# A change to a kernel

A Trainium2 kernel in Tile. Each change is traced through the code before it is run; then its result is given, and at the end why.

## The inputs

From the reference program:

~~~python
D_MODEL = 1024
BATCH = 1
SEQ = 256
DEPTH = 2
N_HEADS = 16
HEAD_DIM = D_MODEL // N_HEADS
Q_BLOCK = 128
MOBA_BLOCK = 256
MOBA_TOPK = 3
N_BUCKETS = 32
MAX_DISTANCE = 128
D_FF = 2816
N_EXPERTS = 8
TOP_K = 2
D_FF_EXPERT = 3584
N_DENSE = (DEPTH + 1) // 2
N_MOE = DEPTH // 2
RMS_EPS = 1e-6
NEG_BIG = -1e30
kernel_name = 'hybrid_stickbreak_moba_moe_block'
_drawn_inputs = setup_inputs
def setup_inputs(seed: int = 0) -> dict:
    key = jax.random.key(seed)
    ks = jax.random.split(key, 14)
    nrm = lambda k, shape, fan_in: jax.random.normal(k, shape, jnp.float32) * fan_in ** -0.5
    x = jax.random.normal(ks[0], (BATCH, SEQ, D_MODEL), jnp.float32)
    w_qkv = nrm(ks[1], (DEPTH, D_MODEL, 3 * D_MODEL), D_MODEL)
    w_o = nrm(ks[2], (DEPTH, D_MODEL, D_MODEL), D_MODEL)
    mixer_norm = 1.0 + 0.02 * jax.random.normal(ks[3], (DEPTH, D_MODEL), jnp.float32)
    ffn_norm = 1.0 + 0.02 * jax.random.normal(ks[4], (DEPTH, D_MODEL), jnp.float32)
    rel_bias = 0.5 * jax.random.normal(ks[5], (N_BUCKETS, N_HEADS), jnp.float32)
    w1 = nrm(ks[6], (N_DENSE, D_MODEL, D_FF), D_MODEL)
    w3 = nrm(ks[7], (N_DENSE, D_MODEL, D_FF), D_MODEL)
    w2 = nrm(ks[8], (N_DENSE, D_FF, D_MODEL), D_FF)
    router = nrm(ks[9], (N_MOE, D_MODEL, N_EXPERTS), D_MODEL)
    e_w1 = nrm(ks[10], (N_MOE, N_EXPERTS, D_MODEL, D_FF_EXPERT), D_MODEL)
    e_w3 = nrm(ks[11], (N_MOE, N_EXPERTS, D_MODEL, D_FF_EXPERT), D_MODEL)
    e_w2 = nrm(ks[12], (N_MOE, N_EXPERTS, D_FF_EXPERT, D_MODEL), D_FF_EXPERT)
    final_norm = 1.0 + 0.02 * jax.random.normal(ks[13], (D_MODEL,), jnp.float32)
    return {'x': x, 'w_qkv': w_qkv, 'w_o': w_o, 'mixer_norm': mixer_norm,
            'ffn_norm': ffn_norm, 'rel_bias': rel_bias, 'w1': w1, 'w3': w3, 'w2': w2,
            'router': router, 'e_w1': e_w1, 'e_w3': e_w3, 'e_w2': e_w2,
            'final_norm': final_norm}
def setup_inputs(seed=0):
    import zlib
    import numpy as np
    out = dict(_drawn_inputs(seed))
    spreads = {}
    factors = {}
    for name, (base, spread) in spreads.items():
        noise = np.random.default_rng([zlib.crc32(name.encode()), seed]).standard_normal(out[name].shape)
        drawn = base * np.exp(spread * noise) if base else spread * noise
        out[name] = __import__('jax').numpy.asarray(drawn.astype(out[name].dtype))
    for name, factor in factors.items():
        out[name] = (out[name] * factor).astype(out[name].dtype)
    return out
~~~

## The kernel

This version passes the check below. Parts that the changes do not touch are left out, as marked.

~~~python
import math
from contextlib import ExitStack
import concourse.bass as bass
import concourse.tile as tile
from concourse import mybir
from concourse.bass import ds
from concourse._compat import with_exitstack
F32 = mybir.dt.float32
F32R = mybir.dt.float32r
BF16 = mybir.dt.bfloat16
AF = mybir.ActivationFunctionType
ALU = mybir.AluOpType
PSUM = bass.MemoryType.PSUM
P = 128
D = 1024
S = 256
NB = S // P
NC = D // P
NH = 16
DH = 64
DFF = 2816
NE = 8
DFE = 3584
FC = 512
EPS = 1e-6
BIG = 1e30
N_BUCKETS = 32
MAX_DISTANCE = 128
RING = 9
RING2 = 5
GRAN = 2048
HALF = GRAN // 2
NV = 384
@with_exitstack
def block_kernel(ctx: ExitStack, tc: tile.TileContext, x, w_qkv, w_o, mixer_norm, ffn_norm,
                 rel_bias, w1, w3, w2, router, e_w1, e_w3, e_w2, final_norm, onehot, out):
    nc = tc.nc
    nc.scalar.preload_act_table_set("natural_log_exp_and_others")
    const = ctx.enter_context(tc.tile_pool(name="const", bufs=1))
    ring = ctx.enter_context(tc.tile_pool(name="ring", bufs=RING))
    split = ctx.enter_context(tc.tile_pool(name="split", bufs=4))
    act = ctx.enter_context(tc.tile_pool(name="act", bufs=1))
    gp = ctx.enter_context(tc.tile_pool(name="gp", bufs=1))
    small = ctx.enter_context(tc.tile_pool(name="small", bufs=2))
    psp = ctx.enter_context(tc.tile_pool(name="psp", bufs=1, space=PSUM))
    dramp = ctx.enter_context(tc.tile_pool(name="dramp", bufs=1, space=bass.MemoryType.DRAM))
    bank = [psp.tile([P, FC], F32, name=f"bank{i}") for i in range(8)]
    jobs = []
    def cols(w, f0, fn, nk=4):
        v = w.rearrange("(c p) f -> p c f", p=P)
        for c in range(0, NC, nk):
            jobs.append((v[:, c:c + nk, f0:f0 + fn], nk, fn))
    def rows(w, f0, fn):
        v = w[f0:f0 + fn].rearrange("(p j) d -> p j d", p=P)
        for j in range(0, fn // P, 2):
            jobs.append((v[:, j:j + 2], 2, D))
    def orows(w, r0):
        v = w[r0:r0 + 512].rearrange("(c p) d -> p c d", p=P)
        for j in range(0, 4, 2):
            jobs.append((v[:, j:j + 2], 2, D))
    fcs = [(0, DFF % FC)] + [(f, FC) for f in range(DFF % FC, DFF, FC)]
    ecs = [(f, min(FC, DFE - f)) for f in range(0, DFE, FC)]
    for layer in range(2):
        for g in range(2):
            for part in range(3):
# ... lines 66 to 87 left out
    def behind(*pairs):
        for a, b in pairs:
            if b is not None:
                tc.add_manual_dep(a.ins, b.ins.name,
                                  mybir.DependencyInfo(mybir.DependencyClass.NoSync,
                                                       mybir.DependencyReason.DATA),
                                  reason="issue order")
    held = [None, None]
    loaded, n_loaded, n_used = [], [0], [0]
    more = []
    def load_next():
        i = n_loaded[0]
        if i >= len(jobs):
            return
        src, nk, fn = jobs[i]
        if more and (i - more[1]) % (RING + RING2) < RING2:
            t = more[0].tile([P, GRAN], F32, name="raw2")
        else:
            t = ring.tile([P, GRAN], F32, name="raw")
        nc.sync.dma_start(t[:, :nk * fn].rearrange("p (c f) -> p c f", f=fn), src)
        loaded.append(t)
        n_loaded[0] += 1
    def stream(n, g=None, hold=(None, None), free=2):
        got = taken = 0
        while got < n:
            ahead = RING + (RING2 if more else 0)
            while n_loaded[0] < min(n_used[0] + ahead, len(jobs)):
                load_next()
            t = loaded[n_used[0]]
            _, nk, fn = jobs[n_used[0]]
            n_used[0] += 1
            k = min(nk, HALF // fn)
            for c0 in range(0, nk, k):
                wh = split.tile([P, HALF], F32R, name="wh")
                wl = split.tile([P, HALF], F32R, name="wl")
                m = k * fn
                src = t[:, c0 * fn:c0 * fn + m]
                if g is None:
                    i0 = nc.scalar.activation(wh[:, :m], src, AF.Copy)
                    i1 = nc.vector.tensor_sub(wl[:, :m], src, wh[:, :m].bitcast(F32))
                    behind((i0, held[0]), (i1, held[1]))
                else:
                    for c in range(k):
                        cs = slice(c * fn, (c + 1) * fn)
                        gc = gcol[:, g, got + c0 + c:got + c0 + c + 1]
                        i0 = nc.scalar.activation(wh[:, cs], src[:, cs], AF.Copy, scale=gc)
                        i1 = nc.vector.scalar_tensor_tensor(
                            wl[:, cs], src[:, cs], gc, wh[:, cs].bitcast(F32), op0=ALU.mult,
                            op1=ALU.subtract)
                        if taken >= free:
                            behind((i0, hold[0]), (i1, hold[1]))
                taken += 1
                for c in range(k):
                    yield wh[:, c * fn:(c + 1) * fn], wl[:, c * fn:(c + 1) * fn]
            got += nk
        assert got == n
    def mm3(ps, s, m, start, stop):
        i0 = nc.tensor.matmul(ps, s[0], m[0], start=start, stop=False)
        nc.tensor.matmul(ps, s[0], m[1], start=False, stop=False)
        i1 = nc.tensor.matmul(ps, s[1], m[0], start=False, stop=stop)
        return i0, i1
    def split_out(src, h, l):
        return (nc.scalar.activation(h, src, AF.Copy),
                nc.vector.tensor_sub(l, src, h.bitcast(F32)))
    ht = [act.tile([P, D], F32, name=f"h{b}") for b in range(NB)]
    layer0 = ExitStack()
    op0 = layer0.enter_context(tc.tile_pool(name="op0", bufs=2))
    grow = op0.tile([4 * NC, P], F32, name="grow", bufs=1)
    nc.scalar.dma_start(grow[:2 * NC], mixer_norm.rearrange("l (c p) -> (l c) p", p=P))
    nc.scalar.dma_start(grow[2 * NC:], ffn_norm.rearrange("l (c p) -> (l c) p", p=P))
    for b in range(NB):
        nc.sync.dma_start(ht[b], x[0, b * P:(b + 1) * P])
        load_next()
    ident = const.tile([P, P], F32, name="ident")
    nc.gpsimd.memset(ident, 0.0)
    nc.gpsimd.affine_select(out=ident, in_=ident, compare_op=ALU.not_equal, fill=1.0, base=0,
                            pattern=[[-1, P]], channel_multiplier=1)
    nc.tensor.transpose(bank[7][:, :4 * NC], grow, ident[:4 * NC, :4 * NC])
    gcol = const.tile([P, 4, NC], F32, name="gcol")
    nc.vector.tensor_copy(gcol.rearrange("p n c -> p (n c)"), bank[7][:, :4 * NC])
    def gain(src, late):
        g = gp.tile([P, D], F32, name="g")
        behind((nc.gpsimd.dma_start(g, src.partition_broadcast(P)), late))
        return g
    mhalf = const.tile([P, 1], F32, name="mhalf")
    nc.gpsimd.memset(mhalf, -0.5)
    ones = const.tile([P, P], F32, name="ones")
    nc.gpsimd.memset(ones, 1.0)
    stri = const.tile([P, P], F32, name="stri")
    nc.gpsimd.memset(stri, 1.0)
    nc.gpsimd.affine_select(out=stri, in_=stri, compare_op=ALU.is_gt, fill=0.0, base=0,
                            pattern=[[1, P]], channel_multiplier=-1)
    iota = const.tile([P, P], F32, name="iota")
    nc.gpsimd.iota(iota, pattern=[[1, P]], base=1, channel_multiplier=0,
                   allow_small_or_imprecise_dtypes=True)
    before = const.tile([P, NE, NE], F32, name="before")
    nc.gpsimd.memset(before, 1.0)
    nc.gpsimd.affine_select(out=before, in_=before, compare_op=ALU.is_gt, fill=0.0, base=0,
                            pattern=[[1, NE], [-1, NE]], channel_multiplier=0)
    rv_d = dramp.tile([NH, P, NV], F32, name="rv_d")
    rb = op0.tile([N_BUCKETS, NH], F32, name="rb", bufs=1)
    nc.gpsimd.dma_start(rb, rel_bias)
    oh = op0.tile([N_BUCKETS, S], F32, name="oh", bufs=1)
    nc.gpsimd.dma_start(oh, onehot)
    nc.tensor.matmul(bank[7][:NH, :S], rb, oh, start=True, stop=True)
    rv = op0.tile([NH, NV], F32, name="rv", bufs=1)
    nc.gpsimd.memset(rv[:, S:], BIG)
    nc.vector.tensor_scalar(rv[:, :S], bank[7][:NH, :S], -1.0, None, op0=ALU.mult)
    def bias_tile(pool, h0, n):
        t = pool.tile([P, n, S], F32, name="bias")
        src = bass.AP(tensor=rv_d.tensor, offset=rv_d.offset + h0 * P * NV + P - 1,
                      ap=[[NV - 1, P], [P * NV, n], [1, S]])
        nc.gpsimd.dma_start(t, src)
        return t
    hn = [act.tile([P, D], F32, name=f"hn{b}") for b in range(NB)]
    xh = [act.tile([P, NC, P], F32R, name=f"xh{b}") for b in range(NB)]
    xl = [act.tile([P, NC, P], F32R, name=f"xl{b}") for b in range(NB)]
    rms = [[const.tile([P, 1], F32, name=f"rms{n}{b}") for b in range(NB)] for n in range(4)]
    powers = []
    def rnorm(b, n):
        ss = small.tile([P, 1], F32, name="ss")
        tmp = xl[b].rearrange("p c t -> p (c t)") if n == 3 else hn[b]
        i0 = nc.scalar.activation(tmp, ht[b], AF.Square, accum_out=ss)
        ms = small.tile([P, 1], F32, name="ms")
        nc.vector.tensor_scalar(ms, ss, 1.0 / D, EPS, op0=ALU.mult, op1=ALU.add)
        powers.append(nc.gpsimd.tensor_tensor(rms[n][b], ms, mhalf, op=ALU.pow))
        return i0
    def turn(b, i):
        ps = bank[3 + 2 * b + i]
        for c in range(4):
            nc.tensor.transpose(ps[:, c * P:(c + 1) * P],
                                ht[b][:, (4 * i + c) * P:(4 * i + c + 1) * P], ident)
        return ps
    def norm_t(b, n):
        for i in range(2):
            i0, i1 = split_out(turn(b, i),
                               xh[b][:, 4 * i:4 * i + 4].rearrange("p c t -> p (c t)"),
                               xl[b][:, 4 * i:4 * i + 4].rearrange("p c t -> p (c t)"))
        behind((rnorm(b, n), i0))
        return i0, i1
    def xs(b, c):
        return xh[b][:, c], xl[b][:, c]
    def attention(layer, op, oh_t, ol_t, hold, bias, mid, then):
        pools = ExitStack()
        wp = pools.enter_context(tc.tile_pool(name=f"wp{layer}", bufs=2))
        rs = rms[layer]
        qs = -0.125 if layer else 0.125
        acc = [[bank[0], bank[1]], [bank[2], bank[7]]]
        qT, kT, vv = {}, {}, {}
        if not layer:
            identb = wp.tile([P, P], BF16, name="identb", bufs=1)
            nc.vector.tensor_copy(identb, ident)
            maskb = wp.tile([P, P], BF16, name="maskb", bufs=1)
            nc.gpsimd.memset(maskb, 0.0)
            nc.gpsimd.affine_select(out=maskb, in_=maskb, compare_op=ALU.is_gt, fill=-BIG, base=0,
                                    pattern=[[1, P]], channel_multiplier=-1)
            tri = wp.tile([P, P], F32, name="tri", bufs=1)
            nc.gpsimd.memset(tri, -1.0)
            nc.gpsimd.affine_select(out=tri, in_=tri, compare_op=ALU.is_ge, fill=0.0, base=0,
                                    pattern=[[-1, P]], channel_multiplier=1)
            ntri = wp.tile([P, P], F32R, name="ntri", bufs=1)
            nc.vector.tensor_copy(ntri, tri)
            nones = wp.tile([P, P], F32R, name="nones", bufs=1)
            nc.vector.tensor_scalar(nones, ones, -1.0, None, op0=ALU.mult)
        def project(g, part, banks=(0, 1)):
            if part == 2:
                t = wp.tile([P, NB, FC], F32, name="v")
                vv[g] = t
            else:
                t = wp.tile([P, 4, S], F32, name="qT" if part == 0 else "kT")
# ... lines 258 to 273 left out
            nat = [op.tile([P, FC], F32, name="nat") for _ in range(NB)]
# ... lines 275 to 285 left out
        def next_bank(n):
            if not layer:
                return bank[(3, 4, 5, 7)[n % 4] if n < 8 else (3, 4, 5)[(n - 8) % 3]]
            rot[0] += 1
            return bank[(3, 4, 5)[rot[0] % 3]]
        def split_head(n):
            g, j = divmod(n, 8)
            return g, j, j // 2, DH * (j % 2)
        def values(n, wT):
            g, j, pr, o = split_head(n)
            ops = bank[6]
            for kb in range(2):
                nc.tensor.matmul(ops[o:o + DH, kb * P:S], vv[g][:, kb, j * DH:(j + 1) * DH],
                                 wT[:, kb * S:kb * P + S], start=kb == 0, stop=kb == 1)
            if j % 2:
                split_out(ops[:, :S], oh_t[:, g * 4 + pr], ol_t[:, g * 4 + pr])
        def stick(n):
# ... lines 303 to 312 left out
            t = wp.tile([P, 3 * P], F32, name="t", bufs=3)
# ... lines 314 to 317 left out
            sh = wp.tile([P, 3 * P], F32R, name="sh", bufs=2)
            sl = wp.tile([P, 3 * P], F32R, name="sl", bufs=2)
# ... lines 320 to 326 left out
            wT = wp.tile([P, 3 * P], F32, name="wT", bufs=2)
# ... lines 328 to 330 left out
        def soft(n):
# ... lines 332 to 338 left out
            s = wp.tile([P, 3 * P], F32, name="t", bufs=3)
            mn = small.tile([P, 2], F32, name="mn", bufs=4)
            sm = small.tile([P, 2], F32, name="sm", bufs=4)
            rs = small.tile([P, 2], F32, name="rsm", bufs=4)
# ... lines 343 to 356 left out
            wT = wp.tile([P, 3 * P], F32, name="wT", bufs=2)
# ... lines 358 to 360 left out
        def w_out(g):
            def part(b, i, w):
                pr = g * 4 + i
                first = None
                for half in range(2):
                    i0, i1 = mm3(acc[b][half],
                        (oh_t[:, pr, b * P:(b + 1) * P], ol_t[:, pr, b * P:(b + 1) * P]),
                        tuple(a[:, half * FC:(half + 1) * FC] for a in w), pr == 0, pr == NC - 1)
                    first = first or i0
                return first, i1
# ... lines 371 to 383 left out
            for b in range(NB):
# ... lines 385 to 389 left out
                for half in range(2):
                    hs = slice(half * FC, (half + 1) * FC)
                    nc.vector.tensor_add(ht[b][:, hs], ht[b][:, hs], acc[b][half])
                then(b)
        def chain(*gens):
            for x in gens:
                yield from x()
        for _ in chain(lambda: project(0, 0), lambda: project(0, 1)):
            pass
        fill0 = chain(lambda: project(0, 2), lambda: project(1, 0), lambda: project(1, 1),
                      lambda: project(1, 2))
        fill1 = w_out(0)
        fill2 = w_out(1)
        def pump(f, n):
            for _ in range(n):
                next(f, None)
        head = soft if layer else stick
        running = {}
        for s in range(NH + 3):
            f, n = (fill0, 7 if s < 8 else 4) if s < 11 else (fill1, 2) if s < 15 else (fill2, 1)
            if s < NH:
                running[s] = head(s)
                next(running[s])
            pump(f, n // 2)
# ... lines 414 to 418 left out
        pools.close()
        mid()
        for _ in fill2:
            pass
    def gate_mul(t, p1, p3, n, rs=None):
        if rs is None:
            nc.scalar.activation(t[:, :n], p1[:, :n], AF.Silu)
            nc.vector.tensor_mul(t[:, :n], t[:, :n], p3[:, :n])
        else:
            nc.scalar.activation(t[:, :n], p1[:, :n], AF.Silu, scale=rs)
            nc.vector.scalar_tensor_tensor(t[:, :n], p3[:, :n], rs, t[:, :n], op0=ALU.mult,
                                           op1=ALU.mult)
        return t
    def hid_t(t, n, ps, a, c):
        k = n // P
        tv = t[:, :n].rearrange("p (f j) -> p j f", j=k)
        for j in range(k):
            nc.tensor.transpose(ps[:, j * P:(j + 1) * P], tv[:, j], ident)
        split_out(ps[:, :n], a[:, :n], c[:, :n])
        return [(a[:, j * P:(j + 1) * P], c[:, j * P:(j + 1) * P]) for j in range(k)]
    def down(ps, hT, j, w, start, stop):
        for half in range(2):
            mm3(ps[half], hT[j], tuple(a[:, half * FC:(half + 1) * FC] for a in w),
                start and j == 0, stop and j == len(hT) - 1)
    def dense_ffn(pool, hold, then):
        y = [[bank[0], bank[1]], [bank[2], bank[7]]]
        pend = None
        last = len(fcs) - 1
        for i, (f0, n) in enumerate(fcs):
            if i == 0:
                for k in range(2):
                    ws = list(stream(NC, 2, hold[0]) if k == 0 else stream(NC, 2, hold[1], 0))
                    for b in range(NB):
                        for c, w in enumerate(ws):
                            mm3(bank[3 + k + 2 * b][:, :n], xs(b, c), w, c == 0, c == NC - 1)
            else:
                for k in range(2):
                    for c, w in enumerate(stream(NC, 2)):
                        for b in range(NB):
                            mm3(bank[3 + k + 2 * b][:, :n], xs(b, c), w, c == 0, c == NC - 1)
            hid = [gate_mul(pool.tile([P, FC], F32, name="hid"), bank[3 + 2 * b], bank[4 + 2 * b],
                            n, rms[2][b]) for b in range(NB)]
            hT = [hid_t(hid[b], n, bank[3 + 2 * b] if i else y[b][0], pool.tile([P, FC], F32R, name="hth"),
                        pool.tile([P, FC], F32R, name="htl")) for b in range(NB)]
            if pend is not None:
                for j, w in enumerate(stream(len(pend[0]))):
                    for b in range(NB):
                        down(y[b], pend[b], j, w, i == 1, False)
            pend = hT
        ws = list(stream(len(pend[0])))
        for b in range(NB):
            for j, w in enumerate(ws):
                down(y[b], pend[b], j, w, False, True)
            for half in range(2):
                hs = slice(half * FC, (half + 1) * FC)
                nc.vector.tensor_add(ht[b][:, hs], ht[b][:, hs], y[b][half])
            then(b)
    hold = [norm_t(b, 0) for b in range(NB)]
    def heads_out(pool):
        return [pool.tile([P, NC, S], F32R, name=n, bufs=1) for n in ("oh_t", "ol_t")]
    attention(0, op0, *heads_out(op0), hold, None, lambda: None,
              lambda b: hold.append(norm_t(b, 2)))
    hold = hold[2:]
    nc.gpsimd.dma_start(rv_d, rv.unsqueeze(1).to_broadcast([NH, P, NV]))
    layer0.close()
    with tc.tile_pool(name="fp", bufs=4) as fp:
        dense_ffn(fp, hold, lambda b: hold.append(norm_t(b, 1)))
    g = gain(ffn_norm[1], powers[-1])
    mp = ctx.enter_context(tc.tile_pool(name="mp", bufs=1))
    rt = mp.tile([P, NC, NE], F32, name="rt")
    nc.gpsimd.dma_start(rt, router[0].rearrange("(c p) e -> p c e", p=P))
    nc.vector.tensor_mul(rt, rt, gcol[:, 3].unsqueeze(2).to_broadcast([P, NC, NE]))
    lg = mp.tile([P, NB, NE], F32, name="lg")
    rank = mp.tile([P, NB, NE], F32, name="rank")
    sel = mp.tile([P, NB, NE], F32, name="sel")
    slot = mp.tile([P, NB, NE], F32, name="slot")
    def route(b):
        lps = bank[0][:, b * NE:(b + 1) * NE]
        for i in range(2):
            ps = turn(b, i)
            xt = hn[b][:, i * FC:(i + 1) * FC]
            if i:
                nc.vector.tensor_copy(xt, ps)
            else:
                i0 = nc.scalar.activation(xt, ps, AF.Copy)
            for c in range(4):
                nc.tensor.matmul(lps, xt[:, c * P:(c + 1) * P], rt[:, 4 * i + c],
                                 start=c + i == 0, stop=c == 3 and i == 1)
        behind((rnorm(b, 3), i0))
        nc.vector.tensor_copy(lg[:, b], lps)
        oth = lg[:, b].unsqueeze(1).to_broadcast([P, NE, NE])
        own = lg[:, b].unsqueeze(2).to_broadcast([P, NE, NE])
        gt = mp.tile([P, NE, NE], F32, name=f"gt{b}")
        eq = mp.tile([P, NE, NE], F32, name=f"eq{b}")
        nc.vector.tensor_tensor(eq, oth, own, op=ALU.is_equal)
        nc.vector.tensor_mul(eq, eq, before)
        nc.vector.tensor_tensor(gt, oth, own, op=ALU.is_gt)
        nc.vector.tensor_add(gt, gt, eq)
        nc.vector.tensor_reduce(rank[:, b], gt, axis=mybir.AxisListType.X, op=ALU.add)
        nc.vector.tensor_scalar(sel[:, b], rank[:, b], 2.0, None, op0=ALU.is_lt)
        pps = bank[4 if b == 0 else 6][:, :NE]
        if b:
            nc.tensor.matmul(pps, ones, sel[:, 0], start=True, stop=False)
        i1 = nc.tensor.matmul(pps, stri, sel[:, b], start=b == 0, stop=True)
        nc.vector.scalar_tensor_tensor(slot[:, b], pps, 1.0, sel[:, b], op0=ALU.add,
                                            op1=ALU.mult)
        for half in range(2):
            hs = slice(half * FC, (half + 1) * FC)
            i0 = nc.scalar.activation(hn[b][:, hs], ht[b][:, hs], AF.Copy, scale=rms[3][b])
            nc.gpsimd.tensor_mul(hn[b][:, hs], hn[b][:, hs], g[:, hs])
        held[0] = i0
        counted.append(i1)
    counted = []
    tiles = {}
    def bias(pool, n):
        if n % 2 == 0:
            tiles[n // 2] = bias_tile(pool, n, 2)
        return tiles[n // 2][:, n % 2]
    def more_ring():
        more.extend([ctx.enter_context(tc.tile_pool(name="ring2", bufs=RING2)), n_loaded[0]])
        while n_loaded[0] < n_used[0] + RING + RING2:
            load_next()
    op = ctx.enter_context(tc.tile_pool(name="op1", bufs=2))
    oh_t, ol_t = heads_out(op)
    attention(1, op, oh_t, ol_t, hold[2:], bias, more_ring, route)
    ep = ctx.enter_context(tc.tile_pool(name="ep", bufs=2))
    sp = [t.rearrange("p c t -> p (c t)") for t in (oh_t, ol_t)]
    hts = [[sp[1][:, (2 * i + j) * FC:(2 * i + j + 1) * FC] for j in range(2)] for i in range(2)]
    ys = [sp[0][:, i * FC:(i + 1) * FC] for i in range(2)]
    pts = [sp[0][:, D + i * S:D + (i + 1) * S].rearrange("p (b t) -> p b t", t=P)
           for i in range(2)]
    top = mp.tile([P, 2, NB, NE], F32, name="top")
    tv = mp.tile([P, 2, NB], F32, name="tv")
    isk = mp.tile([P, 2, NB, NE], F32, name="isk")
    ex = mp.tile([P, 3, NB], F32, name="ex")
    gate = mp.tile([P, NB, NE], F32, name="gate")
    def gates():
        for i in range(2):
            behind((nc.vector.tensor_scalar(isk[:, i], rank, float(i), None, op0=ALU.is_equal),
                    held[1]))
            for b in range(NB):
                nc.vector.scalar_tensor_tensor(top[:, i, b], lg[:, b], rms[3][b], isk[:, i, b],
                                               op0=ALU.mult, op1=ALU.mult)
            nc.vector.tensor_reduce(tv[:, i], top[:, i], axis=mybir.AxisListType.X, op=ALU.add)
        nc.vector.tensor_sub(ex[:, 0], tv[:, 1], tv[:, 0])
        nc.scalar.activation(ex[:, 0], ex[:, 0], AF.Exp)
        nc.vector.tensor_scalar(ex[:, 1], ex[:, 0], 1.0, None, op0=ALU.add)
        nc.vector.reciprocal(ex[:, 1], ex[:, 1])
        nc.vector.tensor_mul(ex[:, 2], ex[:, 0], ex[:, 1])
        for b in range(NB):
            nc.vector.tensor_scalar(gate[:, b], isk[:, 0, b], ex[:, 1, b:b + 1], None,
                                    op0=ALU.mult)
            nc.vector.scalar_tensor_tensor(gate[:, b], isk[:, 1, b], ex[:, 2, b:b + 1],
                                           gate[:, b], op0=ALU.mult, op1=ALU.add)
    def gather(e, banks, later=None):
        eh, el = xh[e % 2], xl[e % 2]
        pe = ep.tile([P, NB, P], F32, name="pe")
        for b in range(NB):
            i1 = nc.vector.tensor_scalar(pe[:, b], iota, slot[:, b, e:e + 1], None,
                                         op0=ALU.is_equal)
        if e == 0:
            held[1] = i1
        for i in range(2):
            ps = bank[banks[i]]
            for b in range(NB):
                for c in range(4):
                    cc = 4 * i + c
                    i0 = nc.tensor.matmul(ps[:, c * P:(c + 1) * P],
                                          hn[b][:, cc * P:(cc + 1) * P], pe[:, b],
                                          start=b == 0 and c == 0, stop=b == NB - 1 and c == 3,
                                          skip_group_check=True)
                    if e or i or c > 1:
                        behind((i0, later))
            split_out(ps, eh[:, 4 * i:4 * i + 4].rearrange("p c t -> p (c t)"),
                      el[:, 4 * i:4 * i + 4].rearrange("p c t -> p (c t)"))
        return eh, el, pe
    def slots(e, pe):
        ps = bank[2]
        pt = pts[e % 2]
        gs = ep.tile([P, 1], F32, name="gs")
        for b in range(NB):
            nc.tensor.transpose(ps[:, b * P:(b + 1) * P], pe[:, b], ident)
        for b in range(NB):
            nc.tensor.matmul(ps[:, S:S + 1], pe[:, b], gate[:, b, e:e + 1],
                             start=b == 0, stop=b == NB - 1, skip_group_check=True)
        nc.scalar.activation(pt.rearrange("p b t -> p (b t)"), ps[:, :S], AF.Copy)
        nc.scalar.activation(gs, ps[:, S:S + 1], AF.Copy)
        return pt, gs
    y = [bank[0], bank[1]]
    def split_y(half, gs):
        yh, yl = ys
        nc.scalar.activation(yh, y[half], AF.Copy, scale=gs)
        nc.vector.scalar_tensor_tensor(yl, y[half], gs, yh.bitcast(F32), op0=ALU.mult,
                                       op1=ALU.subtract)
        return yh, yl
    def scatter(pt, gs, halves=(0, 1)):
        n = 0
        for half in halves:
            hs = slice(half * FC, (half + 1) * FC)
            yh, yl = split_y(half, gs)
            for b in range(NB):
                ps = bank[7] if n % 2 else bank[2]
                n += 1
                nc.tensor.matmul(ps, pt[:, b], yl, start=True, stop=False)
                nc.tensor.matmul(ps, pt[:, b], yh, start=False, stop=True)
                nc.vector.tensor_add(ht[b][:, hs], ht[b][:, hs], ps)
    pend, done = None, None
    eh, el, pe = gather(0, (3, 4), counted[1])
    nxt = None
    k = 0
    most_v = None
    pos2 = mp.tile([P, NB, NE], F32, name="pos2")
    for e in range(NE):
        if e:
            eh, el, pe = nxt
        for i, (f0, n) in enumerate(ecs):
            b1, b3 = (5, 6) if k % 2 == 0 else (3, 4)
            k += 1
            if e == 0 and i == 1:
                held[:] = None, None
            for bk in (b1, b3):
                for c, w in enumerate(stream(NC)):
                    _, last = mm3(bank[bk], (eh[:, c], el[:, c]), w, c == 0, c == NC - 1)
                if pend is not None and bk == b1:
                    hT = hid_t(pend[1], FC, bank[pend[2]], *hts[k % 2])
            t = gate_mul(op.tile([P, FC], F32, name="nat"), bank[b1], bank[b3], n)
            if pend is not None:
                for j, w in enumerate(stream(4)):
                    down(y, hT, j, w, pend[0] == 0, pend[0] == len(ecs) - 1)
            pend = (i, t, b1)
            if i == 0:
                if done is not None:
                    scatter(*done)
                else:
                    gates()
                    g_fin = gain(final_norm, powers[-1])
                    cps = bank[2]
                    for b in range(NB):
                        nc.tensor.matmul(cps[:, :NE], ones, sel[:, b], start=b == 0,
                                         stop=b == NB - 1)
                    most = mp.tile([P, 1], F32, name="most")
                    nc.vector.tensor_reduce(most, cps[:, :NE], axis=mybir.AxisListType.X,
                                            op=ALU.max)
                    most_i = mp.tile([P, 1], mybir.dt.int32, name="most_i")
                    nc.vector.tensor_copy(most_i, most)
                    nc.vector.tensor_scalar(pos2, slot, -float(P), None, op0=ALU.add)
                done = slots(e, pe)
            if i == 3 and e + 1 < NE:
                nxt = gather(e + 1, (2, 7), last)
    hT = hid_t(pend[1], FC, bank[pend[2]], *hts[(k + 1) % 2])
    most_v = nc.values_load(most_i[0:1, 0:1], min_val=0, max_val=S)
    def rest(e):
        pe = ep.tile([P, NB, P], F32, name="pe")
        gs = ep.tile([P, 1], F32, name="gs")
        scr = ring.tile([P, GRAN], F32, name="raw")
        scr2 = ring.tile([P, GRAN], F32, name="raw")
        xe = scr2[:, :D].rearrange("p (c t) -> p c t", t=P)
        pt = scr2[:, D:D + S].rearrange("p (b t) -> p b t", t=P)
        for b in range(NB):
            nc.vector.tensor_scalar(pe[:, b], iota, pos2[:, b, ds(e, 1)], None, op0=ALU.is_equal)
        for b in range(NB):
            nc.tensor.transpose(bank[2][:, b * P:(b + 1) * P], pe[:, b], ident)
        nc.vector.tensor_copy(pt.rearrange("p b t -> p (b t)"), bank[2][:, :S])
        ge = ep.tile([P, NB], F32, name="ge")
        nc.vector.tensor_copy(ge, gate[:, :, ds(e, 1)].rearrange("p b o -> p (b o)"))
        for b in range(NB):
            nc.tensor.matmul(bank[7][:, :1], pe[:, b], ge[:, b:b + 1], start=b == 0,
                             stop=b == NB - 1)
        nc.vector.tensor_copy(gs, bank[7][:, :1])
        for i in range(2):
            for c in range(4):
                cc = 4 * i + c
                for b in range(NB):
                    nc.tensor.matmul(bank[3 + i][:, c * P:(c + 1) * P],
                                     hn[b][:, cc * P:(cc + 1) * P], pe[:, b],
                                     start=b == 0 and c == 0, stop=b == NB - 1 and c == 3,
                                     skip_group_check=True)
            nc.vector.tensor_copy(xe[:, 4 * i:4 * i + 4].rearrange("p c t -> p (c t)"),
                                  bank[3 + i])
        for i, (f0, n) in enumerate(ecs):
            for w, ps in ((e_w1, bank[3]), (e_w3, bank[4])):
                wv = w[0][ds(e, 1)].rearrange("o (c p) f -> p (o c) f", p=P)
                for c in range(0, NC, 4):
                    t = ring.tile([P, GRAN], F32, name="raw")
# ... lines 703 to 714 left out
            for j in range(0, 4, 2):
                t = ring.tile([P, GRAN], F32, name="raw")
# ... lines 717 to 725 left out
        for half in range(2):
# ... lines 727 to 731 left out
    with tc.If(most_v > P):
        with tc.For_i(0, NE) as e:
            rest(e)
    ss = small.tile([P, NB, 2], F32, name="ss2")
    for half in range(2):
        hs = slice(half * FC, (half + 1) * FC)
        for j, w in enumerate(stream(4)):
            mm3(y[half], hT[j], w, False, j == 3)
        scatter(*done, (half,))
        for b in range(NB):
            nc.scalar.activation(hn[b][:, hs], ht[b][:, hs], AF.Square,
                                 accum_out=ss[:, b, half:half + 1])
    for b in range(NB):
        ms = small.tile([P, 1], F32, name="ms")
        nc.vector.tensor_scalar(ms, ss[:, b, 0:1], 1.0 / D, EPS, op0=ALU.mult, op1=ALU.add)
        nc.vector.scalar_tensor_tensor(ms, ss[:, b, 1:2], 1.0 / D, ms, op0=ALU.mult, op1=ALU.add)
        rs = small.tile([P, 1], F32, name="rs")
        nc.gpsimd.tensor_tensor(rs, ms, mhalf, op=ALU.pow)
        for half in range(2):
            hs = slice(half * FC, (half + 1) * FC)
            nc.vector.scalar_tensor_tensor(hn[b][:, hs], ht[b][:, hs], rs, g_fin[:, hs],
                                           op0=ALU.mult, op1=ALU.mult)
            nc.sync.dma_start(out[0, b * P:(b + 1) * P, hs], hn[b][:, hs])
_INS = ['x', 'w_qkv', 'w_o', 'mixer_norm', 'ffn_norm', 'rel_bias', 'w1', 'w3', 'w2', 'router',
        'e_w1', 'e_w3', 'e_w2', 'final_norm']
_OUTS = [((1, S, D), 'float32')]
def _bucket_onehot():
    import numpy as np
    dist = np.arange(S - 1, -1, -1)
    exact = N_BUCKETS // 2
    nf = np.maximum(dist, 1).astype(np.float32)
    large = exact + (np.log(nf / np.float32(exact)) / np.float32(math.log(MAX_DISTANCE / exact))
                     * np.float32(N_BUCKETS - exact)).astype(np.int32)
    bucket = np.where(dist < exact, dist, np.minimum(large, N_BUCKETS - 1))
    return (np.arange(N_BUCKETS)[:, None] == bucket[None, :]).astype(np.float32)
def kernel(**inputs):
    import numpy as _np
# ... lines 769 to 775 left out
    for name, a in given:
        arrays[f"in_{name}_dram"] = a
        args.append(nc.dram_tensor(f"in_{name}_dram", a.shape, _mybir.dt.from_np(a.dtype), kind="ExternalInput").ap())
    for i, (shape, dtype) in enumerate(_OUTS):
        dt = _mybir.dt.from_np(_np.dtype(dtype))
        args.append(nc.dram_tensor(f"out_{i}_dram", shape, dt, kind="ExternalOutput").ap())
# ... lines 782 to 787 left out
~~~

## The check

Each version is built for the chip and then run in the instruction-level simulator with its race detector on. The run must end, and the outputs must be finite and agree with the reference within bounds. A version can fail by a data race, a semaphore race, a deadlock, NaN or inf, wrong values, a read of memory that it has not written, or a refusal by the build. The simulator fills memory that was never written with NaN and refuses most reads of bytes that still belong to an earlier tile. Tile gives a tile its slot at its first write; tiles of one tag take their slots in the order in which the code first writes them, while other ready work may be reordered; a deadlock over slots is found when the kernel is built. The race detector takes semaphore waits and drains, with what follows from them, as order. Queue order serves between TensorE's matmuls and transposes, except in the row-tile case below; on another engine it does not order a compute instruction's write after an earlier compute instruction's read, whatever the distance. It also counts as data races, when nothing orders them, two engines on one PSUM bank and 32-partition quadrant, reads included; two matmuls from different row tiles of one tiling mode into one bank and quadrant; and two Pool instructions in which different Q7 cores both read or both write the same 16 partitions, the cores being counted from each operand's start partition. A wait on an engine's compute instruction covers its earlier compute instructions. Most reads of SBUF or PSUM bytes last written under another tensor's name are refused, padding included.

## Change 1, to the kernel above

~~~diff
--- before.py
+++ after.py
@@ -27,7 +27,7 @@
 N_BUCKETS = 32
 MAX_DISTANCE = 128
 RING = 9
-RING2 = 5
+RING2 = 6
 GRAN = 2048
 HALF = GRAN // 2
 NV = 384
@@ -40,7 +40,6 @@
     ring = ctx.enter_context(tc.tile_pool(name="ring", bufs=RING))
     split = ctx.enter_context(tc.tile_pool(name="split", bufs=4))
     act = ctx.enter_context(tc.tile_pool(name="act", bufs=1))
-    gp = ctx.enter_context(tc.tile_pool(name="gp", bufs=1))
     small = ctx.enter_context(tc.tile_pool(name="small", bufs=2))
     psp = ctx.enter_context(tc.tile_pool(name="psp", bufs=1, space=PSUM))
     dramp = ctx.enter_context(tc.tile_pool(name="dramp", bufs=1, space=bass.MemoryType.DRAM))
@@ -125,7 +124,8 @@
                 if g is None:
                     i0 = nc.scalar.activation(wh[:, :m], src, AF.Copy)
                     i1 = nc.vector.tensor_sub(wl[:, :m], src, wh[:, :m].bitcast(F32))
-                    behind((i0, held[0]), (i1, held[1]))
+                    if taken >= free:
+                        behind((i0, hold[0]), (i1, hold[1]))
                 else:
                     for c in range(k):
                         cs = slice(c * fn, (c + 1) * fn)
@@ -165,22 +165,18 @@
     nc.tensor.transpose(bank[7][:, :4 * NC], grow, ident[:4 * NC, :4 * NC])
     gcol = const.tile([P, 4, NC], F32, name="gcol")
     nc.vector.tensor_copy(gcol.rearrange("p n c -> p (n c)"), bank[7][:, :4 * NC])
-    def gain(src, late):
-        g = gp.tile([P, D], F32, name="g")
-        behind((nc.gpsimd.dma_start(g, src.partition_broadcast(P)), late))
-        return g
     mhalf = const.tile([P, 1], F32, name="mhalf")
     nc.gpsimd.memset(mhalf, -0.5)
-    ones = const.tile([P, P], F32, name="ones")
+    ones = const.tile([P, P], BF16, name="ones")
     nc.gpsimd.memset(ones, 1.0)
-    stri = const.tile([P, P], F32, name="stri")
+    stri = const.tile([P, P], BF16, name="stri")
     nc.gpsimd.memset(stri, 1.0)
     nc.gpsimd.affine_select(out=stri, in_=stri, compare_op=ALU.is_gt, fill=0.0, base=0,
                             pattern=[[1, P]], channel_multiplier=-1)
-    iota = const.tile([P, P], F32, name="iota")
+    iota = const.tile([P, P], BF16, name="iota")
     nc.gpsimd.iota(iota, pattern=[[1, P]], base=1, channel_multiplier=0,
                    allow_small_or_imprecise_dtypes=True)
-    before = const.tile([P, NE, NE], F32, name="before")
+    before = const.tile([P, NE, NE], BF16, name="before")
     nc.gpsimd.memset(before, 1.0)
     nc.gpsimd.affine_select(out=before, in_=before, compare_op=ALU.is_gt, fill=0.0, base=0,
                             pattern=[[1, NE], [-1, NE]], channel_multiplier=0)
@@ -203,14 +199,13 @@
     xh = [act.tile([P, NC, P], F32R, name=f"xh{b}") for b in range(NB)]
     xl = [act.tile([P, NC, P], F32R, name=f"xl{b}") for b in range(NB)]
     rms = [[const.tile([P, 1], F32, name=f"rms{n}{b}") for b in range(NB)] for n in range(4)]
-    powers = []
     def rnorm(b, n):
         ss = small.tile([P, 1], F32, name="ss")
         tmp = xl[b].rearrange("p c t -> p (c t)") if n == 3 else hn[b]
         i0 = nc.scalar.activation(tmp, ht[b], AF.Square, accum_out=ss)
         ms = small.tile([P, 1], F32, name="ms")
         nc.vector.tensor_scalar(ms, ss, 1.0 / D, EPS, op0=ALU.mult, op1=ALU.add)
-        powers.append(nc.gpsimd.tensor_tensor(rms[n][b], ms, mhalf, op=ALU.pow))
+        nc.gpsimd.tensor_tensor(rms[n][b], ms, mhalf, op=ALU.pow)
         return i0
     def turn(b, i):
         ps = bank[3 + 2 * b + i]
@@ -227,7 +222,7 @@
         return i0, i1
     def xs(b, c):
         return xh[b][:, c], xl[b][:, c]
-    def attention(layer, op, oh_t, ol_t, hold, bias, mid, then):
+    def attention(layer, op, oh_t, ol_t, hold, bias, late, mid, then):
         pools = ExitStack()
         wp = pools.enter_context(tc.tile_pool(name=f"wp{layer}", bufs=2))
         rs = rms[layer]
@@ -407,6 +402,8 @@
         running = {}
         for s in range(NH + 3):
             f, n = (fill0, 7 if s < 8 else 4) if s < 11 else (fill1, 2) if s < 15 else (fill2, 1)
+            if s == 12:
+                late()
             if s < NH:
                 running[s] = head(s)
                 next(running[s])
@@ -476,21 +473,20 @@
     hold = [norm_t(b, 0) for b in range(NB)]
     def heads_out(pool):
         return [pool.tile([P, NC, S], F32R, name=n, bufs=1) for n in ("oh_t", "ol_t")]
-    attention(0, op0, *heads_out(op0), hold, None, lambda: None,
+    attention(0, op0, *heads_out(op0), hold, None, lambda: None, lambda: None,
               lambda b: hold.append(norm_t(b, 2)))
     hold = hold[2:]
     nc.gpsimd.dma_start(rv_d, rv.unsqueeze(1).to_broadcast([NH, P, NV]))
     layer0.close()
     with tc.tile_pool(name="fp", bufs=4) as fp:
         dense_ffn(fp, hold, lambda b: hold.append(norm_t(b, 1)))
-    g = gain(ffn_norm[1], powers[-1])
     mp = ctx.enter_context(tc.tile_pool(name="mp", bufs=1))
     rt = mp.tile([P, NC, NE], F32, name="rt")
     nc.gpsimd.dma_start(rt, router[0].rearrange("(c p) e -> p c e", p=P))
     nc.vector.tensor_mul(rt, rt, gcol[:, 3].unsqueeze(2).to_broadcast([P, NC, NE]))
     lg = mp.tile([P, NB, NE], F32, name="lg")
     rank = mp.tile([P, NB, NE], F32, name="rank")
-    sel = mp.tile([P, NB, NE], F32, name="sel")
+    sel = mp.tile([P, NB, NE], BF16, name="sel")
     slot = mp.tile([P, NB, NE], F32, name="slot")
     def route(b):
         lps = bank[0][:, b * NE:(b + 1) * NE]
@@ -508,8 +504,8 @@
         nc.vector.tensor_copy(lg[:, b], lps)
         oth = lg[:, b].unsqueeze(1).to_broadcast([P, NE, NE])
         own = lg[:, b].unsqueeze(2).to_broadcast([P, NE, NE])
-        gt = mp.tile([P, NE, NE], F32, name=f"gt{b}")
-        eq = mp.tile([P, NE, NE], F32, name=f"eq{b}")
+        gt = mp.tile([P, NE, NE], BF16, name="gt")
+        eq = mp.tile([P, NE, NE], BF16, name="eq")
         nc.vector.tensor_tensor(eq, oth, own, op=ALU.is_equal)
         nc.vector.tensor_mul(eq, eq, before)
         nc.vector.tensor_tensor(gt, oth, own, op=ALU.is_gt)
@@ -525,10 +521,16 @@
         for half in range(2):
             hs = slice(half * FC, (half + 1) * FC)
             i0 = nc.scalar.activation(hn[b][:, hs], ht[b][:, hs], AF.Copy, scale=rms[3][b])
-            nc.gpsimd.tensor_mul(hn[b][:, hs], hn[b][:, hs], g[:, hs])
+            nc.gpsimd.tensor_mul(hn[b][:, hs], hn[b][:, hs], gains[half])
         held[0] = i0
         counted.append(i1)
-    counted = []
+    counted, gains = [], []
+    def load_gains():
+        for half in range(2):
+            t = op.tile([P, FC], F32, name="nat")
+            src = ffn_norm[1, half * FC:(half + 1) * FC]
+            nc.gpsimd.dma_start(t, src.partition_broadcast(P))
+            gains.append(t)
     tiles = {}
     def bias(pool, n):
         if n % 2 == 0:
@@ -540,11 +542,13 @@
             load_next()
     op = ctx.enter_context(tc.tile_pool(name="op1", bufs=2))
     oh_t, ol_t = heads_out(op)
-    attention(1, op, oh_t, ol_t, hold[2:], bias, more_ring, route)
+    attention(1, op, oh_t, ol_t, hold[2:], bias, load_gains, more_ring, route)
     ep = ctx.enter_context(tc.tile_pool(name="ep", bufs=2))
     sp = [t.rearrange("p c t -> p (c t)") for t in (oh_t, ol_t)]
     hts = [[sp[1][:, (2 * i + j) * FC:(2 * i + j + 1) * FC] for j in range(2)] for i in range(2)]
     ys = [sp[0][:, i * FC:(i + 1) * FC] for i in range(2)]
+    pes = [sp[0][:, D + (2 + i) * S:D + (3 + i) * S].rearrange("p (b t) -> p b t", t=P)
+           for i in range(2)]
     pts = [sp[0][:, D + i * S:D + (i + 1) * S].rearrange("p (b t) -> p b t", t=P)
            for i in range(2)]
     top = mp.tile([P, 2, NB, NE], F32, name="top")
@@ -572,7 +576,7 @@
                                            gate[:, b], op0=ALU.mult, op1=ALU.add)
     def gather(e, banks, later=None):
         eh, el = xh[e % 2], xl[e % 2]
-        pe = ep.tile([P, NB, P], F32, name="pe")
+        pe = pes[e % 2]
         for b in range(NB):
             i1 = nc.vector.tensor_scalar(pe[:, b], iota, slot[:, b, e:e + 1], None,
                                          op0=ALU.is_equal)
@@ -584,7 +588,7 @@
                 for c in range(4):
                     cc = 4 * i + c
                     i0 = nc.tensor.matmul(ps[:, c * P:(c + 1) * P],
-                                          hn[b][:, cc * P:(cc + 1) * P], pe[:, b],
+                                          hn[b][:, cc * P:(cc + 1) * P], pe[:, b].bitcast(F32),
                                           start=b == 0 and c == 0, stop=b == NB - 1 and c == 3,
                                           skip_group_check=True)
                     if e or i or c > 1:
@@ -597,9 +601,9 @@
         pt = pts[e % 2]
         gs = ep.tile([P, 1], F32, name="gs")
         for b in range(NB):
-            nc.tensor.transpose(ps[:, b * P:(b + 1) * P], pe[:, b], ident)
+            nc.tensor.transpose(ps[:, b * P:(b + 1) * P], pe[:, b].bitcast(F32), ident)
         for b in range(NB):
-            nc.tensor.matmul(ps[:, S:S + 1], pe[:, b], gate[:, b, e:e + 1],
+            nc.tensor.matmul(ps[:, S:S + 1], pe[:, b].bitcast(F32), gate[:, b, e:e + 1],
                              start=b == 0, stop=b == NB - 1, skip_group_check=True)
         nc.scalar.activation(pt.rearrange("p b t -> p (b t)"), ps[:, :S], AF.Copy)
         nc.scalar.activation(gs, ps[:, S:S + 1], AF.Copy)
@@ -622,6 +626,15 @@
                 nc.tensor.matmul(ps, pt[:, b], yl, start=True, stop=False)
                 nc.tensor.matmul(ps, pt[:, b], yh, start=False, stop=True)
                 nc.vector.tensor_add(ht[b][:, hs], ht[b][:, hs], ps)
+    def final_gain():
+        t, r = [ring.tile([P, GRAN], F32, name="raw") for _ in range(2)]
+        nc.gpsimd.dma_start(r[:1, :D], final_norm.unsqueeze(0))
+        nc.gpsimd.memset(r[:1, D:D + P], 1.0)
+        for half, ps in enumerate((bank[2], bank[7])):
+            hs = slice(half * FC, (half + 1) * FC)
+            nc.tensor.matmul(ps, r[:1, D:D + P], r[:1, hs], start=True, stop=True)
+            nc.scalar.activation(t[:, hs], ps, AF.Copy)
+        return t
     pend, done = None, None
     eh, el, pe = gather(0, (3, 4), counted[1])
     nxt = None
@@ -634,10 +647,10 @@
         for i, (f0, n) in enumerate(ecs):
             b1, b3 = (5, 6) if k % 2 == 0 else (3, 4)
             k += 1
-            if e == 0 and i == 1:
-                held[:] = None, None
             for bk in (b1, b3):
-                for c, w in enumerate(stream(NC)):
+                if bk == b3:
+                    held[:] = None, None
+                for c, w in enumerate(stream(NC, hold=held)):
                     _, last = mm3(bank[bk], (eh[:, c], el[:, c]), w, c == 0, c == NC - 1)
                 if pend is not None and bk == b1:
                     hT = hid_t(pend[1], FC, bank[pend[2]], *hts[k % 2])
@@ -651,7 +664,6 @@
                     scatter(*done)
                 else:
                     gates()
-                    g_fin = gain(final_norm, powers[-1])
                     cps = bank[2]
                     for b in range(NB):
                         nc.tensor.matmul(cps[:, :NE], ones, sel[:, b], start=b == 0,
@@ -662,16 +674,20 @@
                     most_i = mp.tile([P, 1], mybir.dt.int32, name="most_i")
                     nc.vector.tensor_copy(most_i, most)
                     nc.vector.tensor_scalar(pos2, slot, -float(P), None, op0=ALU.add)
-                done = slots(e, pe)
+                    place = slots(e, pe)
+                done = place
             if i == 3 and e + 1 < NE:
                 nxt = gather(e + 1, (2, 7), last)
+                place = slots(e + 1, nxt[2])
+            if e == NE - 1 and i == len(ecs) - 2:
+                g_fin = final_gain()
     hT = hid_t(pend[1], FC, bank[pend[2]], *hts[(k + 1) % 2])
     most_v = nc.values_load(most_i[0:1, 0:1], min_val=0, max_val=S)
     def rest(e):
-        pe = ep.tile([P, NB, P], F32, name="pe")
         gs = ep.tile([P, 1], F32, name="gs")
         scr = ring.tile([P, GRAN], F32, name="raw")
         scr2 = ring.tile([P, GRAN], F32, name="raw")
+        pe = scr2[:, D + S:D + 2 * S].rearrange("p (b t) -> p b t", t=P)
         xe = scr2[:, :D].rearrange("p (c t) -> p c t", t=P)
         pt = scr2[:, D:D + S].rearrange("p (b t) -> p b t", t=P)
         for b in range(NB):
~~~

### Trace

**Step 1, the diff in order.**
- `RING2` goes 5 to 6; pool `gp` goes.
- `stream`, ungained path: the edges come from `hold` and only once `taken >= free`.
- `gain` and `powers` go.
- `ones`, `stri`, `iota`, `before`, `sel`, `gt`, `eq` become BF16; `gt`/`eq` share one tag each in `mp`.
- `attention` gains `late`, called at s == 12; `load_gains` writes two `nat` tiles that `route` reads.
- `pe` moves from `ep` into `sp[0]` (F32R), read through `.bitcast(F32)`; in `rest` it moves into `scr2`.
- `final_gain` takes two `raw` tiles and banks 2 and 7.
- `slots(e + 1)` runs at i == 3; `place` carries its result.
- `held` is cleared at `bk == b3`.

**Step 2, space.** The final phase is within 5 KiB of the limit, so it is added in bytes per partition, padded to 32.
- ring 9·8192 = 73728; ring2 6·8192 = 49152; split 8·4096 = 32768; act 8·4096 = 32768.
- op1: nat 4096 + 16384 = 20480.
- const: 512+128+32+256+256+256+128+8·32 = 1824.
- small: ss, ms, ss2, rs 256, plus mn, sm, rsm 384 = 640.
- mp: rt 256, lg 64, rank 64, sel 32, slot 64, gt 128, eq 128, top 128, tv 32, isk 128, ex 32, gate 64, pos2 64, most 32, most_i 32 = 1248.
- ep: gs 64 + ge 64 = 128.

The sum is 212736. The Trainium skill's SBUF page gives 224 − 16 = about 208 KiB, about 212,800 usable, so it fits by about 100. The old version came to 212384. The layer phases only shrink, since `gp` goes. The printed tiles decide; a tile in an unprinted line is not counted.

**Step 3, BF16 constants.** Does any value lose bits? `iota` holds 1..128, exact with 8 significant bits. `before`, `stri`, `ones`, `sel`, `gt`, `eq` hold 0 or 1 (`gt + eq` is at most 1). `tensor_reduce` sums into `rank`, which stays F32, so the accumulation is not low precision. `matmul(pps, stri, sel[:, b])` and `matmul(pps, ones, sel[:, 0])` have BF16 on both sides and sum in fp32 PSUM. `nones` is a `tensor_scalar` of `ones` and gives −1 exactly. The comparison with F32 `slot` is done in fp32. Values are unchanged.

**Step 4, shared `gt`/`eq`.** For b = 1 `eq` takes its slot after `tensor_add(gt, gt, eq)` of b = 0, and `gt` after that `tensor_reduce`. Neither waits on something later.

**Step 5, gains in `nat`.** Is a `nat` slot still wanted by `project` at s = 12? `fill0` is pumped only for s < 11, and `values` needs `vv[1]` from it; its yields are left out (`project` is partly hidden). Heads 8 to 15 need its results, so the projections are traced before s = 12. Both slots are then freed by earlier readers. Each DMA writes all [128, 512] of its tile; `gains[half]` matches `hs`, and [128, 512] multiplies [128, 512] on Pool, all SBUF. The next `nat` is `gate_mul` at e = 0, i = 0, after both `route` calls are traced. `op` is bound before `attention(1, ...)` calls the closure. No cycle of slots.

**Step 6, hold edges.** At e = 0, i = 0, `b1`, `held` is [route's activation, last `pe` write], both traced earlier, and each edge stays on its own engine. The first two splits are free and use two of four `wh`/`wl` slots after those of `w_out`. Neither `route` nor `gather` uses a split slot, so the free ones cannot starve them. `held[:] = None, None` comes when the `b1` generator is finished. `gates` then finds `held[1]` None and `behind` skips it; its data dependencies on `rank` and `lg` remain.

**Step 7, `pe` in `sp[0]`.** Width is 2048: `ys` 0..1023, `pts` 1024..1535, `pes` 1536..2047, disjoint and in bounds. The first write, `tensor_scalar(pe[:, b], ...)`, comes after the w_out reads of `oh_t`, the same tile, which Tile tracks. F32R holding 0 or 1 is exact; the bitcast gives F32 beside F32 `hn`, `gate` and `ident`. e = 0 uses pes[0]; at i = 3 gather(1) uses pes[1]; at e = 1, i = 3 gather(2) rewrites pes[0], whose last reader was slots(0). At e = 6 gather(7) writes pes[1], last read by slots(5 + 0) traced at e = 4.

**Step 8, `place`.** At e = 0, i = 0: slots(0), done = place. At i = 3 place = slots(1), writing pts[1] and the second `gs`. At e = 1, i = 0 scatter(done 0) reads pts[0], then done = slots(1). At i = 3 slots(2) writes pts[0], already scattered. At e = 7, i = 0 expert 6 is scattered and done becomes expert 7, used in the tail. `gate` is written at e = 0, i = 0. Bank 2 is read by gather's `split_out` before the transposes of `slots`; Tile waits there.

**Step 9, ring order.** `more[1]` is the first of the new loads: six go to ring2, then nine to ring, period 15. `stream` leaves n_loaded = n_used + 8, so `more_ring` loads seven; the seventh waits for the job in use, as five-plus-one did before.

**Step 10, `final_gain`.** At e = 7, i = 5, nine jobs remain: 4 + 2 + 3, all loaded. With E the first expert job, if more[1] = E + 8 the last are 320..328, mod 15 positions 5..13: eight in ring, one free. If `w_out`, partly hidden, leaves E + 7, all nine are in ring and none is free. `r` is written first and takes the first slot to come free; `t` needs the next release. The splits of i = 6 do not depend on `t`, so they can be scheduled and free a slot. Neither case closes a cycle. `r[:1, :D]` comes from DMA and `r[:1, D:D + P]` from memset, so every matmul byte is written. K = 1, N = 512 fills one bank; 1.0 times the gain gives the row on 128 partitions. Banks 2 and 7 are idle since the scatter, and ACT reads after the matmul.

**Step 11, `rest`.** `scr2` columns: xe 0..1023, pt 1024..1279, pe 1280..1535. Live in the ring at that point: two jobs and `g_fin`, leaving six of nine; `scr`, `scr2` and the weight tiles fit.

**Step 12, weighing.** No fault was followed to a failure. The riskiest points are the margin of about 100 bytes, closed by the sum against about 212,800, and the `t` slot, closed by `r` being written first and the i = 6 splits being independent of it. The forecast is a pass.

Verdict before the run: it passes the check (chance of passing: 83 in 100).

### Result

The version deadlocked.

~~~text
DeadlockException: Deadlock detected!
Tile raw_12078 (needed by I-12063, BassTileConditionalBlock from kernel.py::748) is waiting for a slot of tag 'raw' (without tag= or offset=, a tile's tag is its name) of pool 'ring' (bufs=9); only 1 of that tag's slots is held (by raw_11906), but this control-flow block can't start until as many are free as its body uses.
If the tiles on a line above must be live at the same time, raise bufs= for their tag or give some of them another tag.
  line 798, in kernel: with _tile.TileContext(nc, schedule_with_timeline_sim=True) as tc:
~~~

## Trying a fix

The message says that `raw_12078`, needed by the conditional block, waits although only `raw_11906` holds one of the nine `ring` slots. The body of `rest` writes `scr`, `scr2` and, per chunk, four projection and two further `raw` tiles, far more than nine, so the block needs all nine free at its start. `final_gain` takes `t` from `ring`; it becomes `g_fin`, read only after the `tc.If`, so it is likely `raw_11906`. Its readers need the `ht` that follows the block: a cycle. The last weight tiles can go earlier, as their splits do not need the block. The line `t, r = [ring.tile(...)]` set this off. This repair keeps `g_fin` out of that tag. `ring2` has room and the printed body never uses it; a new tile would exceed the margin of about 100 bytes.

~~~diff
--- before.py
+++ after.py
@@ -628,5 +628,6 @@
                 nc.vector.tensor_add(ht[b][:, hs], ht[b][:, hs], ps)
     def final_gain():
-        t, r = [ring.tile([P, GRAN], F32, name="raw") for _ in range(2)]
+        t = more[0].tile([P, GRAN], F32, name="raw2")
+        r = ring.tile([P, GRAN], F32, name="raw")
         nc.gpsimd.dma_start(r[:1, :D], final_norm.unsqueeze(0))
         nc.gpsimd.memset(r[:1, D:D + P], 1.0)
~~~

`g_fin` now holds a `raw2` slot, so all nine `raw` slots can become free: `r` ends with its two matmuls, and the last loads end with splits that fit the four `wh` and `wl` slots. At `final_gain` every load is already traced and at most a few of the nine remaining jobs sit in `ring2`, so `t` finds a slot and blocks none. Space stays 212736 bytes. What remains is a race or value fault that the deadlock hid. Chance of passing: 84 in 100.

The patched version passed the check.

The run confirms that the nine `raw` slots suffice once the gain has left that tag; it does not show which tile was `raw_11906`, and the patched version was not run on a chip. The patch cures the fault for the check. It gives up one `raw2` slot from `final_gain` to the end, when every load is already traced. Another place, untried, is to call `final_gain` after the `tc.If`.

## Why change 1 failed

The rule is the message's own: a control-flow block cannot start until as many slots of a tag are free as its body uses, so a tile read only after the block must not sit among them. Before the change the gain lay in the pool `gp`, which the block never touched. The weight tiles fetched ahead for the tail likely lost their slots to splits that ran before the block.

On a chip. The build stops while the instructions are being ordered, so no program exists and nothing reaches a chip.

On a chip. The build stops while the instructions are being ordered, so no program exists and nothing reaches a chip.

The trace in hindsight. Step 11 went wrong: "Live in the ring at that point: two jobs and `g_fin`, leaving six of nine; `scr`, `scr2` and the weight tiles fit." It treated the block like straight-line code in which weight tiles recycle slots. It never counted the 44 allocations of `rest`, 2 + 7·6, nor saw that `g_fin`, which it named as live, keeps its slot across `tc.If` and so stops the block from starting.

The "two jobs" were also wrong, since the message lists one held slot. Likely the four splits of the three tail jobs, for which `split` has `bufs=4`, could run ahead of the block and free all three.

In step 10 the sentence "Neither case closes a cycle" was false: the step examined only whether `t` could obtain a slot, not when it would give it back. Step 12 ranked the `t` slot as closed on the same ground. The byte sum in step 2 recounts correctly, and it still holds for the patched version.

To carry over. When a tile moves into a rotating tag that a Tile `If` or loop body also allocates from, compare its last reader with the block: if the read comes after, the slots the body uses must be free without it.
